# A change to a kernel

A Trainium2 kernel in Tile. Each change is traced through the code before it is run; then its result is given, and at the end why.

## The inputs

From the reference program:

~~~python
D_MODEL = 1024
BATCH = 1
SEQ = 256
DEPTH = 1
CHUNK = 64
N_META = 16
BLOCK = math.gcd(N_META, CHUNK)
N_MIXERS = 2
N_LAYERS_A = (DEPTH + N_MIXERS - 1) // N_MIXERS
N_LAYERS_B = DEPTH // N_MIXERS
EPS = 1e-6
D_FF = 2816
A_HEADS = 8
A_DK = D_MODEL // 2 // A_HEADS
A_DV = D_MODEL // A_HEADS
A_CONV = 4
A_QK = A_HEADS * A_DK
A_V = A_HEADS * A_DV
A_COLS = 2 * A_QK + 2 * A_V + 2 * A_HEADS
B_HEADS = 8
B_DK = 128
B_DV = D_MODEL // B_HEADS
B_F = B_HEADS * B_DK
B_I = B_HEADS * B_DV
B_COLS = 2 * B_F + 2 * B_I
DEPTH_2 = 2
N_A_LAYERS = DEPTH_2 // 2
N_B_LAYERS = DEPTH_2 - N_A_LAYERS
NEG_INF = -1e30
GDN_QK_HEADS = 8
GDN_V_HEADS = 16
GDN_HEAD_DIM = 128
GDN_QK_DIM = GDN_QK_HEADS * GDN_HEAD_DIM
GDN_V_DIM = GDN_V_HEADS * GDN_HEAD_DIM
GDN_CONV_DIM = 2 * GDN_QK_DIM + GDN_V_DIM
GDN_IN_DIM = GDN_CONV_DIM + GDN_V_DIM + 2 * GDN_V_HEADS
GDN_CONV_WIDTH = 4
GDN_CHUNK = 64
SWA_Q_HEADS = 16
SWA_KV_HEADS = 4
SWA_GROUP = SWA_Q_HEADS // SWA_KV_HEADS
SWA_WINDOW = 128
def setup_inputs(seed=0):
    out = dict(first_inputs(seed))
    for name, value in second_inputs(seed + 1).items():
        if name != "x":
            out[name + "_2"] = value
    return out
def setup_inputs(seed=0):
    import zlib
    import numpy as np
    out = dict(_drawn_inputs(seed))
    spreads = {}
    factors = {'a_conv_b': 3.451,
     'a_norm_w_2': 4.205,
     'a_out_norm_w_2': 6.774,
     'kv_norm_w_2': 8.0,
     'b_norm_w_2': 8.0,
     'b_sinks_2': 197.091,
     'ffn_norm_w_2': 4.184,
     'ffn_conv_b_2': 4.063,
     'final_norm_w_2': 22.533,
     'rel_bias_table_2': 3.201}
    for name, (base, spread) in spreads.items():
        noise = np.random.default_rng([zlib.crc32(name.encode()), seed]).standard_normal(out[name].shape)
        drawn = base * np.exp(spread * noise) if base else spread * noise
        out[name] = jnp.asarray(drawn.astype(out[name].dtype))
    for name, factor in factors.items():
        out[name] = (out[name] * factor).astype(out[name].dtype)
    return out
~~~

## The kernel

This version passes the check below. Parts that the changes do not touch are left out, as marked.

~~~python
import math
from contextlib import ExitStack, contextmanager
import numpy as np
import concourse.bass as bass
import concourse.tile as tile
from concourse import mybir
from concourse._compat import with_exitstack
F32 = mybir.dt.float32
F32R = mybir.dt.float32r
I32 = mybir.dt.int32
AF = mybir.ActivationFunctionType
ALU = mybir.AluOpType
AX = mybir.AxisListType
PSUM = bass.MemoryType.PSUM
DRAM = bass.MemoryType.DRAM
D = 1024
KD = 8
NM = 16
SEQ = 256
TT = NM + SEQ
KF = 22
EPS = 1e-6
NEG = -1e30
G_COL = 0
AC_W = 96
AC_B = AC_W + 32
GC_W = AC_B + 8
FC_W = GC_W + 128
FC_B = FC_W + 2 * 132
# ... lines 30 to 37 stand in the diff
K_ML = 256
NKC = 512
class Weave:
    def __init__(self, pe, dve):
        self.pe, self.fill_dve = pe, dve
        self.now = self.dve = self.block = self.pool = 0.0
        self.done, self.fillers, self.chains, self.active, self.delayed = set(), [], [], [], []
        self.free = [0.0] * 8
    def mark(self, *name):
        self.done.add(name)
    def work(self, d, after=0.0):
        self.dve = max(self.dve, self.now + after) + d
        return self.dve
    def later(self, gen, t):
        self.delayed.append([t, gen])
    def gate(self, depth):
        while self.now < self.free[-depth]:
            yield self.free[-depth]
    def step(self):
        while self.fillers:
# ... lines 58 to 63 left out
            if r is None:
                self.now += self.pe
                self.work(self.fill_dve)
# ... lines 67 to 72 left out
    def advance(self, c, pool):
        try:
            cost, lat, d = next(c[1])
            self.now += cost
            c[0] = (self.work(d) if d else self.now) + lat
        except StopIteration:
            pool.remove(c)
    def need(self, name):
        while name not in self.done:
            ready = [c for c in self.delayed if c[0] <= self.now]
            if ready:
                self.advance(ready[0], self.delayed)
            elif not self.step():
                self.now = min([c[0] for c in self.delayed] + [self.block])
    def run(self, conc):
        while self.chains or self.active or self.delayed or self.fillers:
            for c in list(self.chains):
                if len(self.active) < conc and all(d in self.done for d in c[0]):
                    self.active.append([self.now, c[1]])
                    self.chains.remove(c)
            pick = None
            for pool in (self.delayed, self.active):
                for c in pool:
                    if pick is None and c[0] <= self.now:
                        pick = (c, pool)
            if pick is not None:
                self.advance(*pick)
            elif not self.step():
                self.now = min([c[0] for c in self.delayed + self.active] + [self.block])
@with_exitstack
def stack_kernel(ctx, tc, w, xt, cols, rows, gw, baw, rel, kc, kb, out):
    nc = tc.nc
    V, S, P_, T_ = nc.vector, nc.scalar, nc.gpsimd, nc.tensor
    const = ctx.enter_context(tc.tile_pool(name="const", bufs=1))
    wraw = ctx.enter_context(tc.tile_pool(name="wraw", bufs=4))
    wspl = ctx.enter_context(tc.tile_pool(name="wspl", bufs=5))
# ... lines 109 to 111 left out
    pp = ctx.enter_context(tc.tile_pool(name="pp", bufs=1, space=PSUM))
    rot = [0]
    def ps_mm(tag=None):
        if tag is None:
            rot[0] += 1
            tag = "st" if rot[0] % 3 == 0 else "mm"
        return pp.tile([128, 512], F32, name=tag, tag=tag, bufs=2 if tag == "st" else 4)
    def ps_ax():
        return pp.tile([128, 512], F32, name="ax", tag="ax", bufs=2)
    def after(first, then):
        tc.add_manual_dep(then.ins, first.ins.name,
                          mybir.DependencyInfo(mybir.DependencyClass.NoSync, mybir.DependencyReason.DATA),
                          reason="order")
    lastw, lastmm = [None], [None]
# ... lines 126 to 131 stand in the diff
        if raw is None:
# ... lines 133 to 139 stand in the diff
        pool = state["extra"] if in_extra(u) else wspl
        hi = pool.tile([128, 1024], F32R, name="whi", tag="whi")
        lo = pool.tile([128, 1024], F32R, name="wlo", tag="wlo")
# ... lines 143 to 150 stand in the diff
        with tc.tile_pool(name="wx", bufs=3) as pool:
            state["extra"], state["end"] = pool, (first + tiles) // 8
            yield
            state["extra"] = None
    def ahead(cur, want):
        while state["next"] < NH and state["next"] <= want:
            u = state["next"]
            extra = in_extra(u)
            live = [v for v in range(cur, u) if state["half"][v][2] is (state["extra"] if extra else wspl)]
            if u > cur and len(live) >= (3 if extra else 5):
                break
            load_half(u)
            state["next"] += 1
    def wtile(base, i):
        t = base + i
        hf = t // 8
        u = hf
# ... lines 168 to 171 left out
        ahead(hf, u)
        hi, lo, _ = state["half"][hf]
        c = (t % 8) * 128
        return hi[:, c:c + 128], None if lo is None else lo[:, c:c + 128]
# ... lines 176 to 182 left out
    raw0 = wraw.tile([128, 1024], F32, name="raw", tag="raw")
# ... lines 184 to 188 left out
    for u in range(1, 4):
        raws.append(wraw.tile([128, 1024], F32, name="raw", tag="raw"))
# ... lines 191 to 211 left out
    def mm3(ps, wt, x, first, last):
        hi, lo = wt
        xhh, xll = x
        T_.matmul(ps, hi, xhh, start=first, stop=False)
        T_.matmul(ps, hi, xll, start=False, stop=False)
        lastmm[0] = T_.matmul(ps, lo, xhh, start=False, stop=last)
# ... lines 218 to 222 left out
    def proj(base, nm, kt, rhs, T, evac, group=0, mid=None, pss=None):
        m = 0
        if group:
# ... lines 226 to 235 left out
            if mid is not None:
# ... lines 237 to 245 left out
        V.tensor_scalar(out=t.bitcast(I32), in0=v.bitcast(I32), scalar1=1, scalar2=None,
                        op0=ALU.logical_shift_right)
        V.tensor_scalar(out=y.bitcast(I32), in0=t.bitcast(I32), scalar1=-1, scalar2=0x5f3759df,
                        op0=ALU.mult, op1=ALU.add)
# ... lines 250 to 255 left out
    def warm(ps, n, dep=None):
        for _ in range(n):
            ins = T_.matmul(ps[:, 0:128], ones, ones, start=True, stop=True)
            if dep is not None:
                after(dep, ins)
    class Norm:
# ... lines 262 to 266 left out
        def add(self, src, warm=True):
            a = self.acc[:, :self.T]
            if self.pe is not None:
                sq = wk.tile([128, TT], F32, name="sq", tag="sq", bufs=3)
                S.activation(out=sq[:, :self.T], in_=src, func=AF.Square)
# ... lines 272 to 275 left out
            elif self.n == 0:
                S.activation(out=a, in_=src, func=AF.Square)
            else:
                sq = wk.tile([128, TT], F32, name="sq", tag="sq", bufs=3)
                S.activation(out=sq[:, :self.T], in_=src, func=AF.Square)
# ... lines 281 to 288 left out
        def finish(self, half=False, act=True, fill=(0, 0)):
# ... lines 290 to 296 left out
            if pa is None:
                pa = ps_ax()
                for src in (self.acc, self.last):
                    for i, o in enumerate(offs):
                        ins = T_.matmul(pa[:, i:i + 1], src[:, o:o + 128], ones[:, 0:1],
                                        start=src is self.acc and i == 0, stop=src is self.last and i == n - 1)
                if fill[0]:
                    warm(pw, fill[0], ins)
# ... lines 305 to 314 left out
            for i, o in enumerate(offs):
                wd = NM if (T == TT and i == 0) else 128
                ins = T_.transpose(pb[:, o:o + wd], rt[:wd, i:i + 1].to_broadcast([wd, 128]), ident[:wd, :wd])
            if fill[1]:
                warm(pw, fill[1], ins)
# ... lines 320 to 323 left out
    def prep(k, gi, t0):
        hk = h[:, k, t0:]
        S.activation(out=xh[:, k, t0:], in_=hk, func=AF.Identity, scale=gcol(gi, k))
        V.scalar_tensor_tensor(out=xl[:, k, t0:], in0=hk, scalar=gcol(gi, k),
                               in1=xh[:, k, t0:].bitcast(F32), op0=ALU.mult, op1=ALU.subtract)
    def prep_full(k, gi, t0, rb):
# ... lines 330 to 332 left out
        V.scalar_tensor_tensor(out=xn[:, :T], in0=hk, scalar=gcol(gi, k), in1=rb[:, :T],
                               op0=ALU.mult, op1=ALU.mult)
        S.copy(xh[:, k, t0:], xn[:, :T])
        V.tensor_tensor(out=xl[:, k, t0:], in0=xn[:, :T], in1=xh[:, k, t0:].bitcast(F32), op=ALU.subtract)
# ... lines 337 to 341 left out
    def split(dh, dl, src):
        S.copy(dh, src)
        V.tensor_tensor(out=dl, in0=src, in1=dh.bitcast(F32), op=ALU.subtract)
    def down(base, kt, rhs, T, t0, post, fin, group=0, pss=None):
        if post is None:
# ... lines 347 to 365 left out
    def ffn(base, T, t0, rb, conv, post, fin, group=4, gi=None):
        with tc.tile_pool(name="hid", bufs=1) as hp, more_weights(base, 66 * KD):
# ... lines 368 to 370 left out
            def evac(m, ps):
# ... lines 372 to 375 left out
                if conv is None:
# ... lines 377 to 397 left out
            proj(base, 2 * KF, KD, xrhs(t0), T, evac, group=group, mid=None if gi is None else lambda: rescale(gi, t0, rb))
# ... lines 399 to 411 left out
    nc.gpsimd.dma_start(out=rowt, in_=bass.AP(tensor=rows.tensor, offset=rows.offset, ap=[[0, 128], [1, 64]]))
# ... lines 413 to 425 left out
    def lnsig(x, n, pool, dep=None):
        a = pool.tile([128, n], F32, name="lg_a")
        V.scalar_tensor_tensor(out=a, in0=x, scalar=-1.0, in1=x, op0=ALU.mult, op1=ALU.max)
        e = pool.tile([128, n], F32, name="lg_e")
        ins = S.activation(out=e, in_=a, func=AF.Exp, scale=-1.0)
        if dep is not None:
            after(dep, ins)
        V.tensor_scalar(out=a, in0=e, scalar1=2.0, scalar2=None, op0=ALU.add)
        V.reciprocal(a, a)
        y = pool.tile([128, n], F32, name="lg_y")
        V.tensor_tensor(out=y, in0=e, in1=a, op=ALU.mult)
        V.tensor_tensor(out=a, in0=y, in1=y, op=ALU.mult)
        V.tensor_scalar(out=e, in0=a, scalar1=1.0 / 17.0, scalar2=None, op0=ALU.mult)
        for d in (15, 13, 11, 9, 7, 5, 3):
            V.scalar_tensor_tensor(out=e, in0=e, scalar=1.0 / d, in1=a, op0=ALU.add, op1=ALU.mult)
        V.scalar_tensor_tensor(out=e, in0=e, scalar=1.0, in1=y, op0=ALU.add, op1=ALU.mult)
# ... lines 442 to 448 left out
    with tc.tile_pool(name="ml", bufs=1) as mp, tc.tile_pool(name="mw", bufs=2) as mq, more_weights(base, 32 * KD):
# ... lines 450 to 453 left out
        P_.memset(va[:, :, :, 128:130], 1.0)
# ... lines 455 to 492 left out
        V.tensor_tensor(out=gr, in0=psg[:16, :TT], in1=rb[:16, :], op=ALU.mult)
# ... lines 494 to 498 left out
        V.tensor_tensor(out=g_sb, in0=pgt[:, 0:48].rearrange("p (a b) -> p a b", a=3),
                        in1=rowt[:, 0:16].unsqueeze(1).to_broadcast([128, 3, 16]), op=ALU.add)
# ... lines 501 to 505 left out
        V.tensor_scalar(out=fx, in0=fx, scalar1=0.0, scalar2=None, op0=ALU.min)
        V.scalar_tensor_tensor(out=lff, in0=lg, scalar=-2.0, in1=fx, op0=ALU.mult, op1=ALU.add)
# ... lines 508 to 519 left out
        V.scalar_tensor_tensor(out=G_[:16, 0, :], in0=psf[:16, 0:8], scalar=-1.0, in1=g_sb[:16, 0, 0:8],
                               op0=ALU.mult, op1=ALU.add)
        V.scalar_tensor_tensor(out=G_[:, 1:3, :], in0=psf[:, 8:24].rearrange("p (a b) -> p a b", a=2), scalar=-1.0,
                               in1=g_sb[:, 1:3, 0:8], op0=ALU.mult, op1=ALU.add)
# ... lines 524 to 532 left out
        V.tensor_tensor_scan(out=mt, data0=gt, data1=gt, initial=0.0, op0=ALU.max, op1=ALU.max)
# ... lines 534 to 541 left out
        def exp_after(ins):
            after(lastsilu[0], ins)
        def sc(hd):
            p0 = 64 * (hd % 2)
            qh = qk[p0:p0 + 64, hd // 2, :]
            kh = qk[p0:p0 + 64, 4 + hd // 2, :]
            pa = ps_ax()
            for i in range(2):
                T_.transpose(pa[:, i * 128:i * 128 + 128], M_[:, i, hd:hd + 1].to_broadcast([128, 128]), ident)
            T_.matmul(pa[:16, 256:512], kh[:, 0:NM], qh[:, NM:], start=True, stop=True)
            wx = mq.tile([128, 384], F32, name="wx", tag="wx", bufs=3)
            V.scalar_tensor_tensor(out=wx[:, 0:256], in0=pa[:, 0:256], scalar=G_[:, 1, hd:hd + 1],
                                   in1=ml_mask, op0=ALU.subtract, op1=ALU.max)
            V.scalar_tensor_tensor(out=wx[:, 256:384], in0=pa[:, 128:256], scalar=G_[:, 2, hd:hd + 1],
                                   in1=ml_mask[:, 0:128], op0=ALU.subtract, op1=ALU.max)
# ... lines 557 to 602 left out
        V.tensor_tensor(out=em, in0=F_, in1=M_, op=ALU.add)
        exp_after(S.activation(out=em, in_=em, func=AF.Exp, scale=-1.0))
        V.tensor_scalar(out=em, in0=em, scalar1=2.0, scalar2=None, op0=ALU.mult)
        sc(0)
        sc(1)
        for i in range(8):
            num(i)
            if i % 2 == 0 and i < 8:
                ogp(4 + i // 2)
            if i + 2 < 8:
                sc(i + 2)
            if i:
                fin_head(i - 1)
        fin_head(7)
        base += 24 * KD
        down(base, 8, lambda k: (hh[:, k, :], hl[:, k, :]), SEQ, NM, (3, False), fin, group=4)
        base += 8 * KD
# ... lines 620 to 627 stand in the diff
    gx_ = gvp.tile([128, 4096], F32, name="gx", tag="Vn")
    xg = gx_[:, 0:2048].rearrange("p (k t) -> p k t", k=KD)
    u0 = base // 8 + 66
    whole.update({u0: gx_[:, 2048:3072], u0 + 1: gx_[:, 3072:4096], u0 + 2: None, u0 + 3: None})
    def fin(m):
        S.activation(out=xg[:, m, :], in_=h[:, m, NM:], func=AF.Identity, scale=gcol(6, m))
        if m == 0:
            n3.append(Norm(SEQ, True))
        n3[0].add(h[:, m, NM:])
    ffn(base, SEQ, NM, rb, None, (5, True), fin)
    base += 66 * KD
    _, rb = n3[0].finish()
    n4 = Norm(SEQ)
    with tc.tile_pool(name="gd", bufs=1) as gp, tc.tile_pool(name="gw", bufs=2) as gq:
        def unit():
            return gp.tile([128, SEQ], F32, name="u1k", tag="u1k", bufs=55)
        def unit_r():
            return gp.tile([128, SEQ], F32R, name="u1k", tag="u1k", bufs=55)
        Vn = gvp.tile([128, 2, 16, 128], F32, name="Vn", tag="Vn")
        bat = unit()
        nc.gpsimd.dma_start(out=bat, in_=baw.rearrange("p a b -> p (a b)"))
        pss = ps_mm("mm")
        qT, kT = {}, {}
        def conv4(c, ps, scaled=True):
            if not scaled:
                zr = wk.tile([128, TT], F32, name="zr", tag="sq", bufs=3)[:, :SEQ]
                V.tensor_tensor(out=zr, in0=ps, in1=rb[:, :SEQ], op=ALU.mult)
                ps = zr
            wc = lambda tap: colt[:, GC_W + tap * 32 + c:GC_W + tap * 32 + c + 1]
            y = wk.tile([128, TT], F32, name="gy", tag="fu0", bufs=3)[:, :SEQ]
            S.activation(out=y, in_=ps, func=AF.Copy, scale=wc(3))
            for d in (1, 2, 3):
                V.scalar_tensor_tensor(out=y[:, d:], in0=ps[:, :SEQ - d], scalar=wc(3 - d), in1=y[:, d:],
# ... lines 661 to 667 stand in the diff
                return ps_mm()
            nfill[0] += 1
            return ps_mm("st") if nfill[0] % 3 else ps_ax()
        tanh0 = [None]
        def tanh_silu(dst, y):
            t = wk.tile([128, TT], F32, name="vs", tag="fu1", bufs=2)[:, :SEQ]
            tanh0[0] = S.activation(out=t, in_=y, func=AF.Tanh, scale=0.5)
            V.scalar_tensor_tensor(out=dst, in0=t, scalar=1.0, in1=y, op0=ALU.add, op1=ALU.mult)
        def ev_qk(m, ps):
            y = conv4((m + 8) % 16, ps, m >= 4)
# ... lines 678 to 686 stand in the diff
            yield 0.0, 1.0, 0.0
            for i in range(2):
                T_.matmul(pss[:, i * 16 + m:i * 16 + m + 1], sq[:, i * 128:i * 128 + 128], ones[:, 0:1],
                          start=True, stop=True)
            fill.mark("q", m)
            yield 0.43, 0.0, 0.0
        def qkp(m):
            late = ("g",) in fill.done
            yield from fill.gate(3)
            ps = ps_fill(late)[:, :SEQ]
            b0 = base + pos["kq"[m // 8], m % 8] * KD
            for k in range(KD):
                mm3(ps, wtile(b0, k), xrhs(NM)(k), k == 0, k == KD - 1)
                yield
            ev_qk(m, ps)
        def vp(m):
            late = ("g",) in fill.done
            yield from fill.gate(3)
            ps = ps_fill(late)[:, :SEQ]
            b0 = base + pos["v", m] * KD
            for k in range(KD):
                mm3(ps, wtile(b0, k), xrhs(NM)(k), k == 0, k == KD - 1)
# ... lines 709 to 717 stand in the diff
            pt = ps_ax()
            for i in range(2):
                T_.transpose(pt[:, i * 128:i * 128 + 128], y[:, i * 128:i * 128 + 128], ident)
            for i in range(2):
                S.activation(out=Vn[:, i, m, :], in_=pt[:, i * 128:i * 128 + 128], func=AF.Copy,
                             scale=nkh[:, i, m // 2:m // 2 + 1])
            fill.mark("v", m)
            yield 0.43, 0.0, 0.0
        bar = gp.tile([32, SEQ], F32, name="bar")
        bab = gp.tile([128, 2, 32], F32, name="bab")
        def first():
            pss4 = [ps_mm()[:, :SEQ] for _ in range(4)]
            for k in range(KD):
# ... lines 731 to 740 left out
        def gates():
            yield 0.0, 0.8, 0.0
# ... lines 743 to 746 left out
            yield 0.2, 0.3, 0.2
            fill.mark("b")
        ssk = gp.tile([128, 2, 8], F32, name="ssk")
        nq2 = gp.tile([128, 2, 8], F32, name="nq2")
        nk = gp.tile([128, 2, 8], F32, name="nk")
        nkh = gp.tile([128, 2, 8], F32, name="nkh")
        rk2 = gp.tile([128, 2, 8], F32, name="rk2")
        ax_ = gp.tile([128, 2, 16], F32, name="ax_")
        ea = gp.tile([128, 16], F32, name="ea")
        gg = gp.tile([128, 2, 16], F32, name="gg")
        bt = gp.tile([128, 2, 16], F32, name="bt")
        cc = gp.tile([128, 2, 16], F32, name="cc")
        cn = gp.tile([128, 2, 16], F32, name="cn")
        gc = gp.tile([128, 2, 16], F32, name="gc")
        gx = gp.tile([128, 16], F32, name="gx")
        def norms():
# ... lines 763 to 765 left out
            rk = rsqrt_dve(sskf, 16, gp)
# ... lines 767 to 769 left out
            fill.mark("n")
            yield 0.0, 0.0, 2.4
        def norms_q():
# ... lines 773 to 775 left out
            yield 0.0, 0.0, 0.1
            fill.mark("nq")
        def gates2():
            V.tensor_tensor(out=ax_, in0=bab[:, :, 16:32],
                            in1=rowt[:, 16:32].unsqueeze(1).to_broadcast([128, 2, 16]), op=ALU.add)
            axf = ax_.rearrange("p a b -> p (a b)")
            lg = lnsig(axf, 32, gp)
            V.tensor_scalar(out=axf, in0=axf, scalar1=0.0, scalar2=None, op0=ALU.max)
            V.scalar_tensor_tensor(out=axf, in0=lg, scalar=2.0, in1=axf, op0=ALU.mult, op1=ALU.add)
            after(tanh0[0], S.activation(out=ea, in_=rowt[:, 32:48], func=AF.Exp))
            V.scalar_tensor_tensor(out=gg, in0=ax_, scalar=-1.0, in1=ea.unsqueeze(1).to_broadcast([128, 2, 16]),
                                   op0=ALU.mult, op1=ALU.mult)
            S.activation(out=bt, in_=bab[:, :, 0:16], func=AF.Exp, scale=-1.0)
            btf = bt.rearrange("p a b -> p (a b)")
            V.tensor_scalar(out=btf, in0=btf, scalar1=1.0, scalar2=None, op0=ALU.add)
            V.reciprocal(btf, btf)
            for i in range(2):
                V.tensor_tensor(out=cc[:, i, :].rearrange("p (a b) -> p a b", b=2),
# ... lines 794 to 800 stand in the diff
            T_.matmul(pgc[:, 32:48], ones, gg[:, 0, :], start=True, stop=True)
            V.tensor_copy(gc, pgc[:, 0:32].rearrange("p (a b) -> p a b", a=2))
            V.tensor_tensor(out=gx, in0=pgc[:, 32:48], in1=gc[:, 0, :], op=ALU.subtract)
            yield 0.3, 0.3, 0.2
# ... lines 805 to 812 stand in the diff
            b0 = base + pos["z", m] * KD
            for k in range(KD):
                mm3(ps, wtile(b0, k), xrhs(NM)(k), k == 0, k == KD - 1)
                yield
            t = wk.tile([128, TT], F32, name="zt", tag="fu1", bufs=2)[:, :SEQ]
            S.activation(out=t, in_=ps, func=AF.Tanh, scale=0.5)
# ... lines 819 to 825 stand in the diff
            pk = ps_mm("mm")
            T_.matmul(pk[:, 0:256], kt[:, 0:128], kt, start=True, stop=True)
            T_.matmul(pk[:, 256:384], kt[:, 128:256], kt[:, 128:256], start=True, stop=True)
            pq = ps_mm("mm")
            T_.matmul(pq[:, 0:256], kt[:, 0:128], qt, start=True, stop=True)
            T_.matmul(pq[:, 256:384], kt[:, 128:256], qt[:, 128:256], start=True, stop=True)
            pqm = gq.tile([128, 2, 128], F32, name="pqm", tag="pqm", bufs=1)
            V.tensor_tensor(out=pqm, in0=pq[:, 0:384].rearrange("p (a b) -> p a b", a=3)[:, 0:3:2, :],
                            in1=tri.unsqueeze(1).to_broadcast([128, 2, 128]), op=ALU.mult)
            U, A[q8], N21[q8] = [unit(), unit()], [unit(), unit(), unit()], unit()
            pgs = ps_mm("mm")
            for j in range(2):
                vh = 2 * q8 + j
                pg = pgs[:, j * 256:j * 256 + 256]
                for i in range(2):
                    T_.transpose(pg[:, i * 128:i * 128 + 128], gc[:, i, vh:vh + 1].to_broadcast([128, 128]), ident)
                dc = gq.tile([128, 384], F32, name="dc", tag="dc", bufs=2)
                for i in range(2):
                    S.activation(out=dc[:, i * 256:i * 256 + 128], in_=pg[:, i * 128:i * 128 + 128], func=AF.Relu,
                                 scale=-1.0, bias=gc[:, i, vh:vh + 1])
                S.activation(out=dc[:, 128:256], in_=pg[:, 128:256], func=AF.Exp, bias=gx[:, vh:vh + 1])
                dv = dc.rearrange("p (a b) -> p a b", a=3)[:, 0:3:2, :]
                S.activation(out=dv, in_=dv, func=AF.Exp, scale=-1.0)
                for i in range(2):
# ... lines 850 to 942 stand in the diff
            px = ps_mm("mm")
            for b in (0, 64):
                for g in range(4):
                    T_.matmul(px[b:b + 32, g * 32:g * 32 + 32], r32[b + 32:b + 64, g, :],
                              Y[b + 32:b + 64, g, b + 32:b + 64], start=True, stop=True)
                for g in range(4 if b == 0 else 0):
                    T_.matmul(px[b + 32:b + 64, g * 32:g * 32 + 32], Y[b + 32:b + 64, g, b + 32:b + 64],
                              r32[b + 32:b + 64, g, :], start=True, stop=True)
            for b in (0, 64):
# ... lines 952 to 958 stand in the diff
                T_.matmul(pr[64:128, g * 64:g * 64 + 64], us(g, 0, 64, 64, 64), X[0:64, g, 0:64], start=True, stop=True)
            S.copy(r64[64:128], pr[64:128, 0:256].rearrange("p (g n) -> p g n", g=4))
            yield 0.43, 0.7, 0.0
            px = ps_mm("mm")
# ... lines 963 to 969 stand in the diff
            pcs = [unit(), unit()]
            pc = [pcs[g // 2][:, (g % 2) * 128:(g % 2) * 128 + 128] for g in range(4)]
            fill.need(("v", 2 * q8))
            fill.need(("v", 2 * q8 + 1))
            pw = ps_mm("mm")
            for j in range(2):
                vh = 2 * q8 + j
                T_.matmul(pw[:, j * 128:j * 128 + 128], Y[:, 2 * j], Vn[:, 0, vh, :], start=True, stop=True)
                S.activation(out=pc[2 * j], in_=pw[:, j * 128:j * 128 + 128], func=AF.Copy,
                             scale=cc[:, 0, vh:vh + 1])
            yield 0.43, 1.0, 0.0
            pw2 = ps_mm("mm")
            for j in range(2):
                T_.matmul(pw2[:, j * 128:j * 128 + 128], n21[:, j * 128:j * 128 + 128], pc[2 * j],
# ... lines 984 to 990 stand in the diff
                T_.matmul(pw3[:, j * 128:j * 128 + 128], Y[:, 2 * j + 1], Vn[:, 1, vh, :], start=True, stop=True)
                S.activation(out=pc[2 * j + 1], in_=pw3[:, j * 128:j * 128 + 128], func=AF.Copy,
                             scale=cc[:, 1, vh:vh + 1])
            yield 0.43, 1.0, 0.0
            yield from outp(q8, pc)
        def outp(q8, pc):
            aa = A.pop(q8)
            po = ps_mm("mm")
            ss = sm.tile([128, 4], F32, name="ss", tag="ss")
            for j in range(2):
                o0 = j * 256
                T_.matmul(po[:, o0:o0 + 128], aa[j][:, 0:128], pc[2 * j], start=True, stop=True)
                T_.matmul(po[:, o0 + 128:o0 + 256], aa[2][:, j * 128:j * 128 + 128], pc[2 * j], start=True, stop=False)
                T_.matmul(po[:, o0 + 128:o0 + 256], aa[j][:, 128:256], pc[2 * j + 1],
                          start=False, stop=True)
            obs = [unit(), unit()]
            ob = [obs[g // 2][:, (g % 2) * 128:(g % 2) * 128 + 128] for g in range(4)]
            for g in range(4):
                S.activation(out=ob[g], in_=po[:, g * 128:g * 128 + 128], func=AF.Square,
                             accum_out=ss[:, g:g + 1])
            rv = sm.tile([128, 4], F32, name="rv", tag="rv")
            V.scalar_tensor_tensor(out=rv.rearrange("p (j i) -> p j i", j=2),
                                   in0=ss.rearrange("p (j i) -> p j i", j=2), scalar=4.0 / 128.0,
                                   in1=nq2[:, :, q8].unsqueeze(1).to_broadcast([128, 2, 2]),
                                   op0=ALU.mult, op1=ALU.add)
# ... lines 1016 to 1022 stand in the diff
            for j in range(2):
                vh = 2 * q8 + j
                fill.need(("z", vh))
                y = gq.tile([128, 256], F32, name="gyo", tag="gyo", bufs=1)
                V.scalar_tensor_tensor(out=y, in0=pt[:, j * 256:j * 256 + 256], scalar=colt[:, WO_C:WO_C + 1],
# ... lines 1028 to 1034 stand in the diff
            while any(("v", m) not in fill.done for m in range(16)):
                yield ("v",)
            acc = [ps_mm("st"), ps_mm("st"), ps_ax(), ps_ax()]
            pss = [acc[j // 2][:, (j % 2) * SEQ:(j % 2) * SEQ + SEQ] for j in range(KD)]
            for k in range(16):
                while ("h", k // 2) not in fill.done:
                    yield ("h", k // 2)
                for j in range(KD):
                    mm3(pss[j], wtile(base_o, KD * k + j), (hhs[k], hls[k]), k == 0 and j % 2 == 0, k == 15 and j % 2 == 1)
                    yield
            for j in range(KD):
                ev_o(j, pss[j])
        def ev_o(m, ps):
            V.tensor_tensor(out=h[:, m, NM:], in0=ps, in1=h[:, m, NM:], op=ALU.add)
# ... lines 1049 to 1066 stand in the diff
    n5 = Norm(SEQ)
    def fin(m):
        prep(m, 7, NM)
        n5.add(h[:, m, NM:])
    bctx = ctx.enter_context(ExitStack())
    bp = bctx.enter_context(tc.tile_pool(name="bias", bufs=1))
    relt = bp.tile([32, 16], F32, name="relt")
    kbt = bp.tile([33, 384], F32, name="kbt")
    msk = bp.tile([16, 384], F32, name="msk")
    bv = bp.tile([16, 384], F32, name="bv")
    Tb = bp.tile([128, 16, 256], F32, name="Tb")
    bvd = gdr.tile([16, 16, 384], F32, name="bvd")
    def bias_in():
        nc.gpsimd.dma_start(out=relt, in_=rel)
        nc.gpsimd.dma_start(out=kbt, in_=kb)
        nc.gpsimd.dma_start(out=msk, in_=bass.AP(tensor=kb.tensor, offset=kb.offset + 32 * 384, ap=[[0, 16], [1, 384]]))
    def bias_rows():
        pb = ps_ax()
        T_.matmul(pb[:16, 0:384], relt, kbt[:32, :], start=True, stop=True)
        V.tensor_tensor(out=bv, in0=pb[:16, 0:384], in1=msk, op=ALU.add)
        nc.gpsimd.dma_start(out=bvd.rearrange("q h x -> h q x"), in_=bv.unsqueeze(1).to_broadcast([16, 16, 384]))
    pace = bp.tile([128, 16], F32, name="pace")
    def bias_tile(a):
        P_.tensor_copy(pace[:, a:a + 1], newest[0].bitcast(F32))
        nc.gpsimd.dma_start(out=Tb[8 * a:8 * a + 8], in_=bass.AP(
            tensor=bvd.tensor, offset=bvd.offset + (a % 2) * 8 * (16 * 384 - 1) + 127 - 16 * (a // 2), ap=[[16 * 384 - 1, 8], [384, 16], [1, 256]]))
# ... lines 1093 to 1095 left out
    ffn(base, SEQ, NM, rb, 0, None, fin, gi=9)
# ... lines 1097 to 1102 left out
    with more_weights(base, 20 * KD), tc.tile_pool(name="at", bufs=1) as ap_, tc.tile_pool(name="aw", bufs=2) as aq:
        kk = ap_.tile([128, 2, SEQ], F32, name="kk")
        vt = ap_.tile([128, 2, 256], F32, name="vt")
        hh = ap_.tile([128, 8, SEQ], F32R, name="ahh")
        hl = ap_.tile([128, 8, SEQ], F32R, name="ahl")
        def ev_kv(m, ps):
            if m < 2:
                V.tensor_tensor(out=kk[:, m, :], in0=ps, in1=rb[:, :SEQ], op=ALU.mult)
            else:
# ... lines 1112 to 1116 left out
                for i in range(2):
                    S.activation(out=vt[:, i, (m - 2) * 128:(m - 2) * 128 + 128], in_=pt[:, i * 128:i * 128 + 128],
                                 func=AF.Copy, scale=rt[:, i:i + 1])
        proj(base, 4, KD, xrhs(NM), SEQ, ev_kv, group=4)
# ... lines 1121 to 1129 left out
        def hq_of(m, hf):
            return (m if m < 4 else m + 4) + 4 * hf
        def sco(m):
# ... lines 1133 to 1136 left out
            for hf in range(2):
                hq = h0 + 4 * hf
                p0 = 64 * hf
                kh = kk[p0:p0 + 64, hq // 8, :]
                qh = qt[p0:p0 + 64, :]
# ... lines 1142 to 1149 left out
                V.reduce_max(out=mx[:, hf, 0:1], in_=s[:, 0:128], axis=AX.X)
                V.reduce_max(out=mx[:, hf, 1:2], in_=s[:, 128:384], axis=AX.X)
                ss.append(s)
# ... lines 1153 to 1155 left out
            for hf in range(2):
                hq = h0 + 4 * hf
                sk = rowt[:, 48 + hq:49 + hq]
                s = ss[hf]
                V.tensor_scalar(out=nm[:, hf, :], in0=mx[:, hf, :], scalar1=sk, scalar2=-1.0,
                                op0=ALU.max, op1=ALU.mult)
                S.activation(out=s[:, 0:128], in_=s[:, 0:128], func=AF.Exp, bias=nm[:, hf, 0:1],
                             accum_out=dn[:, hf, 0:1])
                S.activation(out=s[:, 128:384], in_=s[:, 128:384], func=AF.Exp, bias=nm[:, hf, 1:2],
                             accum_out=dn[:, hf, 1:2])
                S.activation(out=es[:, hf, :], in_=nm[:, hf, :], func=AF.Exp, bias=sk)
# ... lines 1167 to 1169 left out
        def pv(m):
            ss, dn = pts.pop(m)
            pTs = []
            for hf in range(2):
                pt = ps_ax()
                for i in range(3):
                    T_.transpose(pt[:, i * 128:i * 128 + 128], ss[hf][:, i * 128:i * 128 + 128], ident)
                pT = aq.tile([128, 384], F32, name="pT", tag="pT", bufs=3)
                S.copy(pT, pt[:, 0:384])
                pTs.append(pT)
            po = ps_mm("mm" if m >= 6 else None)
            for hf in range(2):
                kv = hq_of(m, hf) // 4
                v0 = vt[:, 0, kv * 64:kv * 64 + 64]
                v1 = vt[:, 1, kv * 64:kv * 64 + 64]
                pT = pTs[hf]
                o0 = hf * 64
# ... lines 1187 to 1189 left out
            on = aq.tile([128, 256], F32, name="on", tag="on", bufs=2)
            V.tensor_tensor(out=on.rearrange("p (n f d) -> p n f d", n=2, f=2),
                            in0=po[:, 0:256].rearrange("p (n f d) -> p n f d", n=2, f=2),
                            in1=dn.rearrange("p f n -> p n f").unsqueeze(3).to_broadcast([128, 2, 2, 64]),
# ... lines 1194 to 1198 left out
            V.tensor_tensor(out=hl[:, m, :], in0=px[:, 0:256], in1=hh[:, m, :].bitcast(F32), op=ALU.subtract)
# ... lines 1200 to 1237 left out
def layout(inputs):
# ... lines 1239 to 1251 left out
    parts += [_tiles(gi[:, :6144], [dict(k=8, q=0, v=16, z=32)[kind] + m for kind, m in GD_ORDER], 4),
# ... lines 1253 to 1255 left out
    wq = f("b_w_q_2")[0].reshape(D, 16, 64)[:, hp].reshape(D, D)
    wo2 = f("b_w_o_2")[0].reshape(16, 64, D)[hp].reshape(D, D)
    parts += [_tiles(f("w_kv_2"), [0, 1, 2, 3], 4), _tiles(wq, d8), _tiles(wo2, d8, 4)]
# ... lines 1259 to 1292 left out
def kernel(**inputs):
# ... lines 1294 to 1298 left out
    for n, a in arrs.items():
        arrays[f"in_{n}"] = a
        args[n] = nc.dram_tensor(f"in_{n}", a.shape, mybir.dt.from_np(a.dtype), kind="ExternalInput").ap()
    out = nc.dram_tensor("out_t", (128, 8, SEQ), F32, kind="ExternalOutput").ap()
# ... lines 1303 to 1308 left out
~~~

## The check

Each version is built for the chip and then run in the instruction-level simulator with its race detector on. The run must end, and the outputs must be finite and agree with the reference within bounds. A version can fail by a data race, a semaphore race, a deadlock, NaN or inf, wrong values, a read of memory that it has not written, or a refusal by the build. The simulator fills memory that was never written with NaN and refuses most reads of bytes that still belong to an earlier tile. Tile gives a tile its slot at its first write; tiles of one tag take their slots in the order in which the code first writes them, while other ready work may be reordered; a deadlock over slots is found when the kernel is built.

## Change 1, to the kernel above

~~~diff
--- before.py
+++ after.py
@@ -30,8 +30,8 @@
 WO_C = FC_B + 88
 NCOL = WO_C + 1
 LOOK = 3
-INVERT_COST = 55.0
-GD_ORDER = [(kind, m) for kind, a, b in (("k", 0, 8), ("q", 0, 4), ("z", 0, 8), ("q", 4, 8), ("z", 8, 16), ("v", 0, 16))
+INVERT_COST = 54.0
+GD_ORDER = [(kind, m) for kind, a, b in (("k", 0, 8), ("q", 0, 8), ("z", 0, 16), ("v", 0, 16))
             for m in range(a, b)]
 K_ID = 0
 K_TRI = 128
@@ -126,6 +126,7 @@
     state = {"next": 0, "half": {}, "extra": None, "end": 0}
     NH = 2 * w.shape[0]
     whole = {}
+    wq, share = [nc.sync], [False]
     def in_extra(u):
         return state["extra"] is not None and u < state["end"] and u % 8 in (1, 4, 7)
     def load_half(u, raw=None):
@@ -133,7 +134,7 @@
             raw = whole.get(u)
             if raw is None:
                 raw = wraw.tile([128, 1024], F32, name="raw", tag="raw")
-            lastw[0] = nc.sync.dma_start(out=raw, in_=w[u // 2, :, (u % 2) * 1024:(u % 2) * 1024 + 1024])
+            lastw[0] = wq[0].dma_start(out=raw, in_=w[u // 2, :, (u % 2) * 1024:(u % 2) * 1024 + 1024])
         if u in whole:
             state["half"][u] = (raw, None, None)
             return
@@ -143,8 +144,8 @@
         for c in ((0, 512), (512, 1024)):
             S.copy(hi[:, c[0]:c[1]], raw[:, c[0]:c[1]])
         for c in ((0, 512), (512, 1024)) if u == 0 else ((0, 1024),):
-            V.tensor_tensor(out=lo[:, c[0]:c[1]], in0=raw[:, c[0]:c[1]], in1=hi[:, c[0]:c[1]].bitcast(F32),
-                            op=ALU.subtract)
+            (P_ if share[0] and u % 2 else V).tensor_tensor(out=lo[:, c[0]:c[1]], in0=raw[:, c[0]:c[1]],
+                                                            in1=hi[:, c[0]:c[1]].bitcast(F32), op=ALU.subtract)
         state["half"][u] = (hi, lo, pool)
     @contextmanager
     def more_weights(first, tiles):
@@ -620,8 +621,8 @@
     _, rb = n2.finish()
     gdr = ctx.enter_context(tc.tile_pool(name="gdr", bufs=1, space=DRAM))
     UG = 4 * 129 * 32
-    ud = [gdr.tile([16, UG], F32, name=f"ud{i}") for i in range(2)]
-    xyd = [gdr.tile([64, 32, 64], F32, name=f"xyd{i}") for i in range(2)]
+    ud = gdr.tile([32, UG], F32, name="ud")
+    xyd = gdr.tile([128, 32, 64], F32, name="xyd")
     n3 = []
     gv = ctx.enter_context(ExitStack())
     gvp = gv.enter_context(tc.tile_pool(name="gv", bufs=1))
@@ -661,7 +662,7 @@
                                        op0=ALU.mult, op1=ALU.add)
             return y
         pos = {km: i for i, km in enumerate(GD_ORDER)}
-        fill = Weave(pe=0.32, dve=0.14)
+        fill = Weave(pe=0.355, dve=0.08)
         nfill = [0]
         def ps_fill(late):
             if not late:
@@ -678,9 +679,9 @@
             dst = unit()
             (kT if m < 8 else qT)[m % 8] = dst
             tanh_silu(dst, y)
-            t = fill.work(1.2 if m >= 4 else 1.55)
+            t = fill.work(1.43 if m >= 4 else 1.85)
             fill.free.append(t)
-            fill.later(sumsq(m, dst), fill.work(0.34, t + 0.6 - fill.now) + 0.3)
+            fill.later(sumsq(m, dst), fill.work(0.47, t + 0.6 - fill.now) + 0.3)
         def sumsq(m, src):
             sq = wk.tile([128, TT], F32, name="sq", tag="sq", bufs=3)
             S.activation(out=sq[:, :SEQ], in_=src, func=AF.Square)
@@ -709,9 +710,9 @@
                 yield
             y = conv4(16 + m, ps)
             tanh_silu(y, y)
-            t = fill.work(1.2)
+            t = fill.work(1.43)
             fill.free.append(t)
-            fill.later(vt(m, y), fill.work(0.34, t + 0.6 - fill.now) + 0.3)
+            fill.later(vt(m, y), fill.work(0.47, t + 0.6 - fill.now) + 0.3)
         def vt(m, y):
             while ("n",) not in fill.done:
                 yield 0.0, 0.5, 0.0
@@ -794,7 +795,7 @@
                                 in0=bt[:, i, :].rearrange("p (a b) -> p a b", b=2),
                                 in1=rk2[:, i, :].unsqueeze(2).to_broadcast([128, 8, 2]), op=ALU.mult)
             V.tensor_scalar(out=cn, in0=cc, scalar1=-1.0, scalar2=None, op0=ALU.mult)
-            yield 0.0, 1.5, 3.6
+            yield 0.0, 1.5, 5.0
             pgc = ps_ax()
             for i in range(2):
                 T_.matmul(pgc[:, i * 16:i * 16 + 16], tri, gg[:, i, :], start=True, stop=True)
@@ -805,8 +806,7 @@
             fill.mark("g")
         N21, A, zs, hhs, hls = {}, {}, {}, {}, {}
         def urows(g):
-            t = ud[g // 16]
-            return bass.AP(tensor=t.tensor, offset=t.offset + (g % 16) * UG, ap=[[128, 128], [UG, 2], [1, 128]])
+            return bass.AP(tensor=ud.tensor, offset=ud.offset + g * UG, ap=[[128, 128], [UG, 2], [1, 128]])
         def zp(m):
             yield from fill.gate(3)
             ps = ps_fill(True)[:, :SEQ]
@@ -819,7 +819,7 @@
             z = unit()
             V.scalar_tensor_tensor(out=z, in0=t, scalar=1.0, in1=ps, op0=ALU.add, op1=ALU.mult)
             zs[m] = z
-            fill.free.append(fill.work(0.34, 0.7))
+            fill.free.append(fill.work(0.42, 0.7))
             fill.mark("z", m)
         def stage1(q8):
             kt, qt = kT.pop(q8), qT.pop(q8)
@@ -850,93 +850,80 @@
                     V.scalar_tensor_tensor(out=U[j][:, i * 128:i * 128 + 128], in0=pk[:, i * 256:i * 256 + 128],
                                            scalar=cn[:, i, vh:vh + 1], in1=dc[:, i * 256:i * 256 + 128],
                                            op0=ALU.mult, op1=ALU.mult)
-                t = fill.work(0.8)
-                fill.later(ustore(q8, j, U[j]), t + 0.5)
+                nc.sync.dma_start(out=urows(4 * q8 + 2 * j), in_=U[j])
                 V.tensor_tensor(out=N21[q8][:, j * 128:j * 128 + 128], in0=pk[:, 128:256], in1=dc[:, 128:256],
                                 op=ALU.mult)
                 V.tensor_tensor(out=A[q8][2][:, j * 128:j * 128 + 128], in0=pq[:, 128:256], in1=dc[:, 128:256],
                                 op=ALU.mult)
                 V.tensor_tensor(out=A[q8][j].rearrange("p (a b) -> p a b", a=2), in0=pqm, in1=dv, op=ALU.mult)
-                fill.work(1.1)
+                fill.work(1.9)
                 yield 0.86, 0.3, 0.0
-        stored = [0]
-        def ustore(q8, j, u):
-            (nc.gpsimd if q8 < 4 else nc.scalar).dma_start(out=urows(4 * q8 + 2 * j), in_=u)
-            stored[0] += 1
-            if stored[0] % 8 == 0:
-                fill.mark("s", stored[0] // 8 - 1)
-            yield 0.0, 0.0, 0.0
-        def front(hf):
-            for q8 in range(4 * hf, 4 * hf + 4):
+        def front():
+            for q8 in range(8):
                 while ("q", 8 + q8) not in fill.done:
                     yield 0.0, 0.5, 0.0
                 yield from stage1(q8)
-            fill.mark("f", hf)
+                if q8 % 4 == 3:
+                    pr = slice(16 * q8 - 48, 16 * q8 + 16)
+                    nc.sync.dma_start(out=B[pr], in_=bass.AP(tensor=ud.tensor, offset=ud.offset + pr.start * 129 * 32,
+                                                             ap=[[129 * 32, 64], [128, 32], [1, 32]]))
+            fill.mark("s")
         B = gp.tile([128, 32, 32], F32, name="B", tag="B")
         Z = gp.tile([128, 32, 32, 2], F32, name="Z", tag="Z")
         P_.memset(Z, 0.0)
         P_.memset(Z.rearrange("p a b t -> p (a b t)")[:, 0:2048:66], 1.0)
         tmp = gp.tile([128, 256], F32, name="tmp")
-        lastinv = [None]
         xyt = [gp.tile([128, 4, 256], F32, name=f"XY{i}") for i in range(3)]
         for t in xyt:
             P_.memset(t, 0.0)
-        def invert(hf):
-            p0 = 64 * hf
-            pr = slice(p0, p0 + 64)
-            X, Y = Z[pr, :, :, 0], Z[pr, :, :, 1]
-            nc.gpsimd.dma_start(out=B[pr], in_=bass.AP(tensor=ud[hf].tensor, offset=ud[hf].offset,
-                                                     ap=[[129 * 32, 64], [128, 32], [1, 32]]))
-            first = None
+        def invert():
+            X, Y = Z[:, :, :, 0], Z[:, :, :, 1]
+            share[0] = False
+            fill.fill_dve = 0.16
             for i in range(31):
                 n = 31 - i
-                t = tmp[pr, 0:n * (i + 1)].rearrange("p (r j) -> p r j", r=n)
-                ins = P_.tensor_tensor(out=t, in0=X[:, i, 0:i + 1].unsqueeze(1).to_broadcast([64, n, i + 1]),
-                                 in1=B[pr, i, i + 1:32].unsqueeze(2).to_broadcast([64, n, i + 1]), op=ALU.mult)
-                if first is None and lastinv[0] is not None:
-                    after(lastinv[0], ins)
-                first = ins
+                t = tmp[:, 0:n * (i + 1)].rearrange("p (r j) -> p r j", r=n)
+                P_.tensor_tensor(out=t, in0=X[:, i, 0:i + 1].unsqueeze(1).to_broadcast([128, n, i + 1]),
+                                 in1=B[:, i, i + 1:32].unsqueeze(2).to_broadcast([128, n, i + 1]), op=ALU.mult)
                 P_.tensor_tensor(out=X[:, i + 1:32, 0:i + 1], in0=X[:, i + 1:32, 0:i + 1], in1=t, op=ALU.add)
-            lastinv[0] = P_.tensor_copy(Y, X.rearrange("p i j -> p j i"))
-            nc.gpsimd.dma_start(out=xyd[hf], in_=Z[pr].rearrange("p a b t -> p a (b t)"))
-            fill.pool = max(fill.pool, fill.now + 6.0) + INVERT_COST
-            yield 0.0, fill.pool + 6.0 - fill.now, 0.0
-            fill.mark("i", hf)
-        turn = [0.0]
+            P_.tensor_copy(Y, X.rearrange("p i j -> p j i"))
+            for hf in range(2):
+                pr = slice(64 * hf, 64 * hf + 64)
+                nc.gpsimd.dma_start(out=xyd[pr], in_=Z[pr].rearrange("p a b t -> p a (b t)"))
+            xyt.append(gp.tile([128, 4, 256], F32, name="XYB", tag="B"))
+            P_.memset(xyt[3], 0.0)
+            fill.pool = max(fill.now, fill.dve) + 9.0 + INVERT_COST
+            yield 0.0, fill.pool + 3.0 - fill.now, 0.0
+            fill.mark("i")
+            share[0] = True
+            fill.fill_dve = 0.08
+            fill.sp = fill.now
         def levels(q8):
             u = [unit(), unit()]
             for j in range(2):
                 nc.sync.dma_start(out=u[j], in_=urows(4 * q8 + 2 * j))
-            t = max(fill.now, turn[0])
-            turn[0] = t + 5.0
-            yield 0.0, t - fill.now, 0.0
-            if q8 < 6:
-                XY = xyt[q8 % 3]
-            elif q8 == 6:
-                XY = gp.tile([128, 4, 256], F32, name="XY", tag="B")
-                P_.memset(XY, 0.0)
-            else:
-                XY = gp.tile([128, 2048], F32, name="XY", tag="Z")[:, 0:1024].rearrange("p (g c) -> p g c", g=4)
-                P_.memset(XY, 0.0)
-            src = xyd[q8 // 4]
+            if q8 == 4:
+                XZ = gp.tile([128, 2, 4, 256], F32, name="XZ", tag="Z")
+                for i in range(2):
+                    P_.memset(XZ[:, i], 0.0)
+                    xyt.append(XZ[:, i])
+            XY = xyt[q8 if q8 < 6 else q8 - 6]
             for a in range(4):
-                ins = nc.sync.dma_start(out=XY[32 * a:32 * a + 32, :, 64 * a:64 * a + 64], in_=bass.AP(
-                    tensor=src.tensor, offset=src.offset + (16 * (q8 % 4) + a) * 2048,
+                nc.sync.dma_start(out=XY[32 * a:32 * a + 32, :, 64 * a:64 * a + 64], in_=bass.AP(
+                    tensor=xyd.tensor, offset=xyd.offset + (16 * q8 + a) * 2048,
                     ap=[[64, 32], [4 * 2048, 4], [1, 64]]))
-                after(lastw[0], ins)
+            fill.sp = max(fill.sp, fill.now) + 2.8
             xyv = XY.rearrange("p g (c t) -> p g c t", t=2)
             X, Y = xyv[:, :, :, 0], xyv[:, :, :, 1]
-            yield 0.0, 3.0, 0.0
+            yield 0.0, fill.sp + 2.0 - fill.now, 0.0
             def us(g, r0, nr, c0, ncl):
                 return u[g // 2][r0:r0 + nr, (g % 2) * 128 + c0:(g % 2) * 128 + c0 + ncl]
             r32 = unit()[:, 0:128].rearrange("p (g n) -> p g n", g=4)
             pr = ps_mm("mm")
             for b in (0, 64):
                 for g in range(4):
-                    ins = T_.matmul(pr[b + 32:b + 64, g * 32:g * 32 + 32], us(g, b, 32, b + 32, 32), X[b:b + 32, g, b:b + 32],
-                                    start=True, stop=True)
-                    if b == 0 and g == 0:
-                        after(lastmm[0], ins)
+                    T_.matmul(pr[b + 32:b + 64, g * 32:g * 32 + 32], us(g, b, 32, b + 32, 32), X[b:b + 32, g, b:b + 32],
+                              start=True, stop=True)
             for b in (32, 96):
                 S.copy(r32[b:b + 32], pr[b:b + 32, 0:128].rearrange("p (g n) -> p g n", g=4))
             yield 0.5, 0.9, 0.0
@@ -952,7 +939,7 @@
                 V.tensor_copy(Y[b:b + 32, :, b + 32:b + 64], px[b:b + 32, 0:128].rearrange("p (g n) -> p g n", g=4))
                 if b == 0:
                     V.tensor_copy(X[32:64, :, 0:32], px[32:64, 0:128].rearrange("p (g n) -> p g n", g=4))
-            yield 1.0, 0.4, 0.8
+            yield 1.0, 0.4, 0.9
             r64 = unit().rearrange("p (g n) -> p g n", g=4)
             pr = ps_mm("mm")
             for g in range(4):
@@ -963,7 +950,7 @@
             for g in range(4):
                 T_.matmul(px[0:64, g * 64:g * 64 + 64], r64[64:128, g, :], Y[64:128, g, 64:128], start=True, stop=True)
             V.tensor_copy(Y[0:64, :, 64:128], px[0:64, 0:256].rearrange("p (g n) -> p g n", g=4))
-            yield 0.43, 0.4, 0.3
+            yield 0.43, 0.4, 0.42
             yield from solve(q8, Y)
         def solve(q8, Y):
             n21 = N21.pop(q8)
@@ -984,7 +971,7 @@
                           start=True, stop=True)
             V.tensor_tensor(out=Vn[:, 1, 2 * q8:2 * q8 + 2, :], in0=Vn[:, 1, 2 * q8:2 * q8 + 2, :],
                             in1=pw2[:, 0:256].rearrange("p (a b) -> p a b", a=2), op=ALU.subtract)
-            yield 0.43, 0.4, 0.34
+            yield 0.43, 0.4, 0.42
             pw3 = ps_mm("mm")
             for j in range(2):
                 vh = 2 * q8 + j
@@ -1016,7 +1003,7 @@
             ro = rsqrt_dve(rv, 4, sm)
             for g in range(4):
                 S.activation(out=ob[g], in_=po[:, g * 128:g * 128 + 128], func=AF.Copy, scale=ro[:, g:g + 1])
-            yield 1.28, 2.7, 1.2
+            yield 1.34, 2.7, 2.6
             pt = ps_mm("mm")
             for g in range(4):
                 T_.transpose(pt[:, g * 128:g * 128 + 128], ob[g], ident)
@@ -1028,7 +1015,7 @@
                                        in1=zs.pop(vh), op0=ALU.mult, op1=ALU.mult)
                 hhs[vh], hls[vh] = unit_r(), unit_r()
                 split(hhs[vh], hls[vh], y)
-            yield 0.85, 0.8, 1.5
+            yield 0.45, 0.8, 1.8
             fill.mark("h", q8)
         base_o = base + 48 * KD
         def op_all():
@@ -1049,18 +1036,19 @@
             prep(m, 9, NM)
             n4.add(h[:, m, NM:])
         first()
+        wq[0], share[0] = nc.scalar, True
         gen = {"k": qkp, "q": lambda m: qkp(8 + m), "v": vp, "z": zp}
         fill.fillers = [gen[kind](m) for kind, m in GD_ORDER[4:]] + [op_all()]
         fill.chains = [([("q", 4)], gates()), ([("q", m) for m in range(8)], norms()),
                        ([("q", m) for m in range(8, 16)], norms_q()), ([("n",), ("b",)], gates2()),
-                       ([("g",)], front(0)), ([("s", 0)], invert(0)), ([("f", 0)], front(1)),
-                       ([("s", 1), ("s", 0)], invert(1))]
+                       ([("g",)], front()), ([("s",)], invert())]
         for q8 in range(8):
-            cond = [("i", q8 // 4)]
-            if 3 <= q8 < 6:
-                cond.append(("h", q8 - 3))
+            cond = [("i",)]
+            if q8 >= 6:
+                cond.append(("h", q8 - 6))
             fill.chains.append((cond, levels(q8)))
         fill.run(6)
+        wq[0], share[0] = nc.sync, False
         base += 64 * KD
     gv.close()
     _, rb = n4.finish()
~~~

### Trace

1. The hunks, in order.
 - `GD_ORDER`: the order becomes k0-7, q0-7, z0-15, v0-15. `INVERT_COST` changes.
 - `load_half`: the weight DMA goes through `wq[0]`, and odd halves may compute `lo` on `P_` when `share[0]` is set.
 - DRAM: `ud` becomes one [32, UG] tile and `xyd` one [128, 32, 64] tile.
 - Weave constants change in several places.
 - `urows` indexes the single `ud`.
 - `stage1` stores U on `nc.sync` directly, and `ustore` is removed. `front` covers all eight q8 and loads B in two halves. `invert` runs once on 128 partitions.
 - `levels`: XY comes from a list of six buffers (`XYB` on tag B, `XZ` on tag Z). `turn` and the manual `after` edges go.
 - Chains: levels 0-5 need only `("i",)`. Levels 6 and 7 need h0 and h1.

2. Order and weights. `layout` also builds its tiles from `GD_ORDER`, and `pos` derives from it, so `base + pos["z", m] * KD` follows. `first()` precedes `GD_ORDER[4:]`, and the first four entries are still k0-3. This closes.

3. `lo` on GpSimd: raw, hi and lo are all SBUF tiles, so the rule that GpSimd has no PSUM access is not touched. A DMA issued from ACT is legal, and Tile adds the waits. `wq` and `share` are set back after `fill.run(6)`. This closes.

4. DRAM addresses. UG = 4·129·32 = 16512. `urows(30)` spans rows 30 and 31 of 32. B's first load has q8 = 3 and `pr` = 0..64, offset 0. The second has q8 = 7 and `pr` = 64..128, offset 64·4128 = 16·UG, which is the row of g = 16. The last read in a matrix is 3·4128 + 31·128 + 31 = 16383, the last of the 16384 floats that the U stores write per matrix, so no unwritten pad is read. Both xyd stores precede the reads at `(16 * q8 + a) * 2048`; at q8 = 7, a = 3 with four g steps of 4·2048 the last index is 115 + 12 = 127. In bounds.

5. Is an xyt entry used before it is appended? `xyt[3]` is appended in `invert` before `mark("i")`. Entries 4 and 5 are appended by level 4's first step. Levels 0-5 enter `active` in order with the same time, and the pick takes the first ready one, so 4 precedes 5. XYB is 4·256·4 = 4096 bytes, equal to B. XZ is 8192, equal to Z. Last uses of B and Z lie in `invert`, so the releases do not wait on later code. `fill.sp` is set before any level runs. Levels 6 and 7 reuse xyt[0] and xyt[1] after h0 and h1; the diagonal and the off-diagonal blocks are all rewritten before use and the zero blocks stay zero. This closes.

6. Units: does the tag `u1k` with `bufs=55` still hold what is live when the levels start? `stage1` makes `[unit(), unit()], [unit(), unit(), unit()], unit()`. U goes free once its store finishes. The three A units live until `A.pop(q8)` in `outp`, and N21 lives until `solve`. `front` now finishes all eight q8 before `mark("s")`, and no level starts before `("i",)`: A and N21 hold 8·4 = 32 slots. kT and qT are popped by then.

7. How many z units exist at that time? All sixteen z fillers precede the v fillers. After "s", `invert` sets `fill.pool` to at least now + 9 + 54 and sleeps 3 more, about 66. Each filler step costs 0.355, and eight make one tile (2.84), so roughly 23 tiles fit. The z gate rests on small DVE work (0.42 + 8·0.16), below 2.84. All sixteen z are therefore emitted before "i" (the left-out lines of `step` hold only the resumption of fillers). Each `z = unit()` is kept until `zs.pop(vh)` in `outp`. That gives 32 + 16 = 48 live units, with none freed before a `solve`.

8. The levels start. `invert` ends in the same `next` that marks "i", so `active` is free for six, and `fill.run(6)` admits levels 0-5 together. Each first step runs `u = [unit(), unit()]` and writes both by `nc.sync.dma_start(out=u[j], in_=urows(...))`, then yields cost 0.0 with latency `fill.sp + 2.0 - fill.now`: 4.8, 7.6, 10.4, 13.2, 16.0, 18.8. As now stays put, all six first steps are emitted before level 0 resumes. Twelve u writes precede level 0's `r32`.
 Count: level 0 takes slots 49-50, level 1 51-52, level 2 53-54, level 3 its first u at 55. Level 3's second u is number 56, and there is no slot.

9. Can anything free one first? Level 0's u is last read by the `us(g, 0, 64, 64, 64)` matmuls, which need X[32:64, :, 0:32], which needs px, which needs r32. r32 is a unit first written after all twelve u, number 61 in the tag's order, so it stands behind number 56. N21[0] needs pc (units, later still). A[0] and zs[0] need `outp`. Every holder of the 55 slots waits on a unit queued behind the blocked one. That is a cycle.

10. Does the count disagree with the passing code? There, levels 3-5 waited for h0 to h2 and levels 4-7 for `("i", 1)`, so levels 0-2 started alone. Even with 48 live, 6 u and level 0's r32 make 55, the exact pool size; u is then released before r64 is written. The gates on levels 3-5, together with `("i", 1)` on levels 4-7, are what kept it within bounds, and the change drops them while `bufs=55` stays.

11. Weighing. Addresses, engines and buffer reuse close. The slot cycle on `u1k` depends on the emission order alone, 60 needed against 55, so it is met on every schedule, when the build allocates slots. The forecast is a deadlock found by the build. What remains uncertain is the left-out part of `step`, which would have to hold back at least five z tiles.

Verdict before the run: it deadlocks (chance of passing: 9 in 100).

### Result

The version deadlocked.

~~~text
DeadlockException: Deadlock detected!
Tile u1k_9054 (needed by I-9056, InstDMACopy from kernel.py::904) is waiting for a slot of tag 'u1k' (without tag= or offset=, a tile's tag is its name) of pool 'gd' (bufs=55); all of that tag's slots are held by u1k_7539, u1k_7540, u1k_7541, u1k_7542, u1k_7585, u1k_7586, u1k_7587, u1k_7588, u1k_7633, u1k_7634, u1k_7635, u1k_7636, u1k_7684, u1k_7685, u1k_7686, u1k_7687, u1k_7749, u1k_7750, u1k_7751, u1k_7752, u1k_7796, u1k_7797, u1k_7798, u1k_7799, u1k_7843, u1k_7844, u1k_7845, u1k_7846, u1k_7882, u1k_7918, u1k_7963, u1k_7964, u1k_7965, u1k_7966, u1k_8000, u1k_8104, u1k_8140, u1k_8176, u1k_821 [cut]
Tile whi_10239 (needed by I-10241, InstTensorCopy from kernel.py::145) is waiting for a slot of tag 'whi' (without tag= or offset=, a tile's tag is its name) of pool 'wspl' (bufs=5); all of that tag's slots are held by whi_10002, whi_10109, whi_9207, whi_9703, whi_9768.
Tile raw_10395 (needed by I-10396, InstDMACopy from kernel.py::137) is waiting for a slot of tag 'raw' (without tag= or offset=, a tile's tag is its name) of pool 'wraw' (bufs=4); all of that tag's slots are held by raw_10237, raw_10268, raw_10333, raw_10364.
If the tiles on a line above must be live at the same time, raise bufs= for their tag or give some of them another tag.
  line 1291, in kernel: with tile.TileContext(nc) as tc:
~~~

## Trying a fix

Steps 6 to 10 found this fault: tag `u1k` with `bufs=55` runs out at a `levels` load of `u`, here `u1k_9054`. The printed holders, a cut list, include eight groups of four for `A` and `N21`. Levels 3 to 5 start ungated; level 6 would join level 3 on `h` 0.

~~~diff
--- before.py
+++ after.py
@@ -1044,7 +1044,5 @@
                        ([("g",)], front()), ([("s",)], invert())]
         for q8 in range(8):
-            cond = [("i",)]
-            if q8 >= 6:
-                cond.append(("h", q8 - 6))
+            cond = [("i",)] + [("h", m) for m in range(q8 - 2)]
             fill.chains.append((cond, levels(q8)))
         fill.run(6)
~~~

Levels 0 to 2 start alone: 48 held units, six `u` and one `r32` make 55. Each `r32` goes free without another unit, and `u` before `r64`. A finished level frees six units and keeps four, so the next one's two fit. The gates also cover the reuse of `xyt[0]` and `xyt[1]` and keep level 4 before 5. The margin is zero if a left-out line holds another unit; a race or a second deadlock could still be hidden. Chance of passing: 77 in 100.

The patched version passed the check.

The patched version passed, which bears out the slot cycle; it was not run on a chip. The patch cures the fault. It gives up the wider overlap of levels 3 to 5, and levels 6 and 7 now wait longer. A larger `bufs` in `unit` and `unit_r` is another place, if space allows. "Levels 3 to 5 start ungated": they still wait for `("i",)`. By the count of 55 the margin is zero in any case; a further held unit in a left-out line would be one too many. The 48 held units rest partly on the left-out body of `step`.

## Why change 1 failed

The rule that decides is the check's: tiles of one tag get their slots at their first writes, in the order in which the code writes them. A waiting tile is therefore hopeless once every holder can be freed only through that tile or one behind it. Before the change, `("h", q8 - 3)` on levels 3 to 5 protected the loads of `u`, since it let only three of levels 0 to 5 hold `u` at once.

On a chip. The build stops while the instructions are being ordered, so no program exists and nothing reaches a chip.

The trace in hindsight. The forecast was right, and steps 6 to 9 decided it. One figure in step 11 is short, since it leaves out level 0's `r32`, number 61 in step 9: with five z tiles held back, 32 + 11 + 12 = 55 fill the pool and level 0's `r32` is still the 56th, so at least six would have to be held back. The result settles the doubt about the slot cycle, but that exactly sixteen z were live, and which level the blocked tile belongs to, remain likely. Step 7 rested on the left-out body of `step`. The DRAM offsets and the buffer reuse of steps 4 and 5 were not run in the failing version, since the build stopped; the patched version ran with the same offsets and buffers and passed, though with more waits before levels 3 to 7.

To carry over. When a change drops a condition that staggers coroutines sharing one tag, count the units already held at that point plus all first writes emitted before any coroutine resumes, and the next first write after them, and compare with `bufs`. A larger sum is not yet a deadlock: it is one when no holder can be freed without the blocked tile or one behind it.
